# A change to a kernel

A Trainium2 kernel in raw Bass. Each change is traced through the code before it is run; then its result is given, and at the end why.

## The inputs

From the reference program:

~~~python
D_MODEL = 1024
BATCH = 1
SEQ = 512
DEPTH = 1
CHUNK = 64
Q_BLOCK = 128
TOKEN_BLOCK = 128
EPS = 1e-6
SB_HEADS = 8
SB_HEAD_DIM = 64
SB_WIDTH = SB_HEADS * SB_HEAD_DIM
MLA_HEADS = 8
MLA_NOPE_DIM = 64
MLA_ROPE_DIM = 32
MLA_QK_DIM = MLA_NOPE_DIM + MLA_ROPE_DIM
MLA_V_DIM = 64
MLA_Q_RANK = 384
MLA_KV_RANK = 256
MLA_WIDTH = MLA_HEADS * MLA_V_DIM
ROPE_THETA = 10000.0
MIX_WIDTH = SB_WIDTH + MLA_WIDTH
IN_SPLITS = (SB_WIDTH, 2 * SB_WIDTH, 3 * SB_WIDTH,
             3 * SB_WIDTH + MLA_Q_RANK,
             3 * SB_WIDTH + MLA_Q_RANK + MLA_KV_RANK)
IN_PROJ_WIDTH = 3 * SB_WIDTH + MLA_Q_RANK + MLA_KV_RANK + MLA_ROPE_DIM
PEER_HEADS = 8
PEER_N_KEYS = 128
PEER_N_EXPERTS = PEER_N_KEYS * PEER_N_KEYS
PEER_KEY_DIM = 256
PEER_HALF_DIM = PEER_KEY_DIM // 2
PEER_TOPK = 16
HEAD_DIM = 64
N_HEADS = D_MODEL // HEAD_DIM
ML_HEADS = N_HEADS // 4
FOX_HEADS = (N_HEADS - ML_HEADS) // 2
MOBA_HEADS = N_HEADS - ML_HEADS - FOX_HEADS
FOX_W = FOX_HEADS * HEAD_DIM
def setup_inputs(seed=0):
    out = dict(first_inputs(seed))
    for name, value in second_inputs(seed + 1).items():
        if name != "x":
            out[name + "_2"] = value
    return out
def setup_inputs(seed=0):
    import zlib
    import numpy as np
    out = dict(_drawn_inputs(seed))
    spreads = {}
    factors = {'attn_norm': 2.718,
     'cq_norm': 5.819,
     'ckv_norm': 3.772,
     'q_norm': 5.11,
     'k_norm': 5.144,
     'sb_out_norm': 5.322,
     'mla_out_norm': 5.332,
     'ffn_norm': 8.0,
     'peer_w_q': 5.248,
     'peer_sub_keys': 5.24,
     'peer_u': 5.77,
     'peer_v': 5.215,
     'b_ada_2': 7.261,
     'norm1_g_2': 8.0,
     'norm2_g_2': 22.819,
     'fox_f_bias_2': 25.389,
     'fox_q_g_2': 23.049,
     'fox_k_g_2': 25.532,
     'ml_conv_b_2': 64.0,
     'ml_i_bias_2': 64.0,
     'ml_f_bias_2': 43.493,
     'ml_h_g_2': 64.0,
     'moba_q_g_2': 24.601,
     'moba_k_g_2': 22.799,
     'ml_conv_w_2': 6.075}
    for name, (base, spread) in spreads.items():
        noise = np.random.default_rng([zlib.crc32(name.encode()), seed]).standard_normal(out[name].shape)
        drawn = base * np.exp(spread * noise) if base else spread * noise
        out[name] = __import__('jax').numpy.asarray(drawn.astype(out[name].dtype))
    for name, factor in factors.items():
        out[name] = (out[name] * factor).astype(out[name].dtype)
    return out
~~~

## The kernel

This version passes the check below. Parts that the changes do not touch are left out, as marked.

~~~python
from contextlib import ExitStack
import math
import numpy as np
import concourse.bass as bass
import concourse.mybir as mybir
F32 = mybir.dt.float32
F32R = mybir.dt.float32r
BF16 = mybir.dt.bfloat16
I32 = mybir.dt.int32
U32 = mybir.dt.uint32
ALU = mybir.AluOpType
ACT = mybir.ActivationFunctionType
AX = mybir.AxisListType.X
ds = bass.ds
P = 128
T = 512
TB = T // P
D = 1024
KD = D // P
EPS = 1e-6
MASKED = -1e30
SB_H, HD = 8, 64
SB_W = SB_H * HD
MLA_H, NOPE, ROPE, MLA_QK, MLA_V = 8, 64, 32, 96, 64
Q_RANK, KV_RANK = 384, 256
# ... lines 26 to 28 left out
PH, PK, PN, PD = 8, 16, 128, 128
# ... lines 30 to 43 left out
def program(nc, a, out):
    with ExitStack() as ctx:
# ... lines 46 to 52 left out
        psum = [ctx.enter_context(nc.psum_tensor(f"bank{i}", [P, 512], F32)) for i in range(2)]
# ... lines 54 to 58 left out
        hT, hT_r = sb_twin("hT", [P, KD, T])
        ident = sb("ident", [P, P])
# ... lines 61 to 69 left out
        cos = sb("cos", [P, TB, ROPE // 2])
        sin = sb("sin", [P, TB, ROPE // 2])
        GQ, GK = 2, 2 + SM_H
# ... lines 73 to 81 left out
        def view(start, *dims, of=None):
            n = math.prod(dims)
            assert start + n <= ARENA, (start, dims)
            ap = arena[:, start:start + n] if of is None else of[:, :]
            if len(dims) == 2:
                ap = ap.rearrange("p (a b) -> p a b", b=dims[1])
            if len(dims) == 3:
                ap = ap.rearrange("p (a b c) -> p a b c", b=dims[1], c=dims[2])
            return ap
# ... lines 91 to 94 left out
        at, place = 0, {}
# ... lines 96 to 118 left out
        def counts_from_zero(sems):
            with nc.Block() as block:
                @block.gpsimd
                def _(pool):
                    for s in sems:
                        pool.sem_clear(s)
        norm_sems = [sem("norm_" + n) for n in ("squared", "mean_ready", "rstd_ready", "normed", "turned", "evacuated")]
# ... lines 126 to 136 left out
                    def _(sync):
                        loads(sync)
                if pool_part:
                    @block.gpsimd
                    def _(pool):
                        pool_part(pool)
# ... lines 143 to 211 left out
        attention_sems = [sem("att_" + n) for n in ("staged", "q_turned", "k_turned", "q_ready", "k_ready", "scores", "half",
                                           "ready_for_exp", "probs_ready", "probs_turned", "turned_out", "summed", "stored")]
        def attention(tag, kind, heads, K, scratch, stage, q_gain, k_gain, v, dst, mask, kbias=None,
                      decay=None, qk_T=None, loads=None):
# ... lines 216 to 239 left out
                    def _(sync):
                        loads(sync)
# ... lines 242 to 529 left out
        R = 6
        GT = 2 * P
        U_RING, V_RING, DIAG, Q_T, SC = 0, R * D, 2 * R * D, 2 * R * D + R * P, 2 * R * D + R * P + 2 * GT
        W_Q = SC + 2 * PH * 2 * PN
        KEYS_T = W_Q + KD * 2 * PD
        TK = KEYS_T + 2 * PH * PN
        PROJ_SB = TK + 1740
        Q_UP = PROJ_SB + TB * 3 * SB_W
        K_FULL = Q_UP + TB * MLA_H * MLA_QK
        V_ALL = K_FULL + TB * MLA_H * MLA_QK
        assert V_ALL + TB * MLA_H * MLA_V <= 37900
        LAT_W = Q_RANK + KV_RANK + ROPE
# ... lines 542 to 545 left out
        proj_sb, proj_lat = view(PROJ_SB, TB, 3 * SB_W), view(SC, TB, LAT_W)
        w_uq, w_ukv = view(W_Q, Q_RANK // P, MLA_H * MLA_QK), view(W_Q + 2304, KV_RANK // P, MLA_H * (NOPE + MLA_V))
        assert W_Q + 2304 + 2048 <= PROJ_SB
        pe_gain_q, pe_gain_k = view(37900, ROPE), view(37932, ROPE)
# ... lines 550 to 558 left out
        up_loaded = sem("up_loaded")
# ... lines 560 to 567 left out
        angles = sem("angles")
# ... lines 569 to 625 left out
            def _(pe):
                pe.wait_ge(const_ready, 1)
                pe.wait_ge(pos_float, 1)
                nc.tensor.transpose(psum[1][:, 0:TB], pos_rows[:, :], ident[0:TB, 0:TB]).then_inc(pos_turned, 1)
                for i in range(2):
                    nc.tensor.transpose(psum[0][0:SM_H, P + 8 + i:P + 9 + i], bias_row[0:1, i, 0:SM_H], ident[0:1, 0:1])
                pe.wait_ge(vec_loaded, 16 * (len(pieces) + len(small_gains)))
                nc.tensor.transpose(psum[0][:, 0:P], vec_rows[:, :], ident[:, :])
                nc.tensor.transpose(psum[0][:, P:P + 8], small_rows[:, :], ident[0:8, 0:8]).then_inc(vec_turned, 1)
# ... lines 635 to 676 left out
            def _(act):
                act.wait_ge(angles, 2)
                nc.scalar.activation(sin[:, :, :].rearrange("p b j -> p (b j)"), ang[:, 3, :], ACT.Sin)
                nc.scalar.activation(cos[:, :, :].rearrange("p b j -> p (b j)"), ang[:, 4, :], ACT.Sin)
                act.wait_ge(vec_ready, 1)
                c0, n = place["c_2"]
                nc.scalar.activation(silu_c[:, :], vec[:, c0:c0 + n], ACT.Silu)
        norm_T("n1_", x, [(0, D)], rows, hT, gain_cols=lambda k: col("attn_norm", k),
               ready=lambda engine, tb: engine.wait_ge(x_loaded[tb], 16), parts=split_h)
        ADA_TILE = 512
        ADA_TILES = 6 * D // ADA_TILE
# ... lines 688 to 691 left out
        ADA_EARLY = 8
        ada_w = [view((Q_UP if t < ADA_EARLY else ADA0) + t % 2 * KD * ADA_TILE, KD, ADA_TILE) for t in range(ADA_TILES)]
        assert ADA0 + 2 * KD * ADA_TILE <= DIAG and Q_UP + 2 * KD * ADA_TILE <= 37900
        ada_loaded, ada_used = [sem("ada_loaded0"), sem("ada_loaded1")], sem("ada_used")
# ... lines 696 to 698 left out
        def load_ada(sync, t):
            if t % ADA_EARLY >= 2:
                sync.wait_ge(ada_used, t - 1)
            sync.dma_start(ada_w[t], w_ada[:, :, t * ADA_TILE:(t + 1) * ADA_TILE]).then_inc(ada_loaded[t % 2], 16)
# ... lines 703 to 713 left out
        def ada_turn(pe, t):
            pe.wait_ge(ada_used, t + 1)
            for c in range(CHUNKS):
                n = t * CHUNKS + c
                ins = nc.tensor.matmul(ada_ps[:, n:n + 1], ada_sum[t % 4][:, c * P:(c + 1) * P], ones[:, 0:1],
                                       start=True, stop=True)
            ins.then_inc(ada_turned, 1)
        in_summed, in_copied, w_in_split = sem("in_summed"), sem("in_copied"), sem("w_in_split")
        with nc.Block() as block:
            @block.sync
            def _(sync):
# ... lines 725 to 732 left out
                sync.dma_start(w_uq, a["w_uq"][0].rearrange("(k p) n -> p k n", p=P)).then_inc(up_loaded, 16)
                sync.dma_start(w_ukv, a["w_ukv"][0].rearrange("(k p) n -> p k n", p=P)).then_inc(up_loaded, 16)
                sync.wait_ge(gain_loaded, 48)
            @block.tensor
            def _(pe):
                for i, (_, n) in enumerate(in_tiles):
                    parts = w_in_hi[i % 2][n], w_in_lo[i % 2][n]
                    pe.wait_ge(w_in_split, i + 1)
                    for tb in range(TB):
                        m = TB * i + tb
                        if m >= 7:
                            pe.wait_ge(in_copied, m - 6)
# ... lines 745 to 752 left out
            def _(act):
                for i, (c0, n) in enumerate(in_tiles):
                    for tb in range(TB):
                        act.wait_ge(in_summed, TB * i + tb + 1)
                        dst = proj_sb[:, tb, c0:c0 + n] if i < 4 else proj_lat[:, tb, c0 - CQ0:c0 - CQ0 + n]
                        nc.scalar.copy(dst, psum[(TB * i + tb) % 7][:, 0:n]).then_inc(in_copied, 1)
            @block.vector
            def _(dve):
                for i, (_, n) in enumerate(in_tiles):
                    dve.wait_ge(w_in_loaded[i % 2], 16 * (i // 2) + 16)
                    if i >= 2:
                        dve.wait_ge(in_summed, TB * (i - 1))
                    split(dve, w_in[i], w_in_hi[i % 2][n], w_in_lo[i % 2][n]).then_inc(w_in_split, 1)
                    for t in (2 * i - 4, 2 * i - 3):
                        if t >= 0:
                            ada_weigh(dve, t)
        latent = view(0, TB, LAT_W)
        q_up, k_full = view(Q_UP, TB, MLA_H * MLA_QK), view(K_FULL, TB, MLA_H * MLA_QK)
# ... lines 771 to 780 stand in the diff
        rms_q, rms_k = view(708, TB * MLA_H), view(740, TB * MLA_H)
        key_rows, keysT = view(1024, 2 * PH, PD), view(KEYS_T, 2 * PH, PN)
        KQ, KKV = Q_RANK // P, KV_RANK // P
        KPE = Q_RANK + KV_RANK
        def load_late_ada(sync):
            for t in range(ADA_EARLY, ADA_EARLY + 2):
                load_ada(sync, t)
        norm_T("n2_", proj_lat, [(0, Q_RANK), (Q_RANK, KV_RANK)], latent, hT, gain_cols=lambda k: col("cq_norm", k),
               loads=load_late_ada)
        up_summed, up_copied = sem("up_summed"), sem("up_copied")
# ... lines 791 to 926 stand in the diff
        def att_places(group, gap, offsets, sb_kT, mla_kT, sb_qT, mla_qT, s_ps, t_ps, o_ps, k_ps, q_ps, scratch, shared):
            p = Att()
            p.group, p.gap, p.offsets = group, gap, offsets
            p.n_max = 2 * P * (group + 1)
# ... lines 931 to 939 left out
        def due(p, slot, stage):
            at = slot - p.offsets[stage]
            u = at // p.gap
            return u + p.group * UNITS if at % p.gap == 0 and 0 <= u < UNITS else None
        def head_due(p, slot, lead):
            at = slot + lead
            n = at // (2 * p.gap)
            return n + p.group * UNITS // 2 if at % (2 * p.gap) == 0 and 0 <= n < UNITS // 2 else None
# ... lines 948 to 951 left out
        def turn_q(p, pe, head):
            kind, h, _, _, _ = head_bufs(p, head)
            K = MLA_QK if kind else HD
# ... lines 955 to 960 stand in the diff
                ins = nc.tensor.transpose(p.q_ps[0:K, i * P:(i + 1) * P], src, ident[:, :])
            ins.then_inc(q_turned, 1)
        def turn_k(p, pe, head):
            kind, h, _, _, _ = head_bufs(p, head)
            K = MLA_QK if kind else HD
# ... lines 966 to 971 stand in the diff
            ins.then_inc(k_turned, 1)
# ... lines 973 to 979 stand in the diff
                                 scale=gains[0:K, 0:1] if kind else float(HD) ** -0.5).then_inc(q_ready, 1)
# ... lines 981 to 987 stand in the diff
                nc.vector.tensor_scalar(kT[0:K, :], p.k_ps[0:K, 0:p.n_max], gains[0:K, 1:2], None,
                                        ALU.mult).then_inc(k_ready, 1)
            else:
                copy(kT[0:K, :], p.k_ps[0:K, 0:p.n_max]).then_inc(k_ready, 1)
# ... lines 992 to 1002 left out
        def log_one_plus(p, act, u):
# ... lines 1004 to 1013 left out
            nc.scalar.activation(o, o, ACT.Ln, bias=1.0).then_inc(logged, 1)
        def before_exp(p, dve, u):
            kind, h, tb, n = unit_of(p, u)
            s = p.s_ps[u % len(p.s_ps)][:, 0:n]
            if kind:
                dve.wait_ge(scored, u + 1)
                after(dve, probs_ready, u - 1)
                nc.vector.tensor_reduce(peak[:, u % 2:u % 2 + 1], s, AX, ALU.max, negate=True).then_inc(ready_for_exp, 1)
# ... lines 1022 to 1031 left out
        def exponents(p, act, u):
# ... lines 1033 to 1035 left out
            if kind:
                after(act, stored, u - 1)
                nc.scalar.activation(p.probs[:, 0:n], p.s_ps[u % len(p.s_ps)][:, 0:n], ACT.Exp, bias=peak[:, u % 2:u % 2 + 1],
                                     accum_out=total[:, u % 2:u % 2 + 1]).then_inc(probs_ready, 1)
            else:
                nc.scalar.activation(p.probs[:, 0:n], p.work1[:, 0:n], ACT.Exp).then_inc(probs_ready, 1)
# ... lines 1042 to 1050 left out
        def copy_probs(p, engine, copy, u):
            kind, h, tb, n = unit_of(p, u)
            engine.wait_ge(turned, u + 1)
            after(engine, summed, u)
            copy(p.probsT[:, 0:n], p.t_ps[:, 0:n]).then_inc(turned_out, 1)
# ... lines 1056 to 1065 left out
        def store_out(p, engine, copy, u):
            kind, h, tb, n = unit_of(p, u)
            engine.wait_ge(summed, u + 1)
            if kind:
                r = recip[:, u % 2:u % 2 + 1]
                nc.vector.reciprocal(r, total[:, u % 2:u % 2 + 1])
                engine.drain()
                nc.vector.tensor_scalar(rows[:, tb, SB_W + h * HD:SB_W + (h + 1) * HD], p.o_ps, r, None,
                                        ALU.mult).then_inc(stored, 1)
# ... lines 1075 to 1093 stand in the diff
                    turn_probs(att_a, pe, u)
                if (u := due(att_a, slot, 0)) is not None:
                    score(att_a, pe, u)
                if (head := head_due(att_a, slot, 3)) is not None:
                    turn_q(att_a, pe, head)
# ... lines 1099 to 1108 stand in the diff
            for slot in A_SLOTS:
                if (u := due(att_a, slot, 7)) is not None:
                    store_out(att_a, dve, nc.vector.tensor_copy, u)
                if (u := due(att_a, slot, 5)) is not None:
# ... lines 1113 to 1118 stand in the diff
        w_q_of = [view(V_RING + Q * KD * 2 * PD, KD, 2 * PD) if Q < EARLY else view(W_Q, KD, 2 * PD) for Q in range(2 * PH)]
        w_q_early = sem("w_q_early")
# ... lines 1121 to 1123 left out
        def query_at(Q, late=False):
            return (3 if late else 0) if Q == 0 else Q + (Q >= EARLY)
        def load_w_q(sync, Q):
            src = w_q_all[:, :, Q % PH * 2 * PD:(Q % PH + 1) * 2 * PD]
            if Q < EARLY:
                sync.dma_start(w_q_of[Q], src).then_inc(w_q_early, 16)
                return
            if Q == EARLY:
                sync.wait_ge(stored, UNITS)
            else:
                sync.wait_ge(q_summed, 2 * query_at(Q - 1) + 2)
            sync.dma_start(w_q_of[Q], src).then_inc(w_q_loaded, 16)
# ... lines 1136 to 1139 left out
                def _(pe):
                    for k in range(KD):
                        pe.wait_ge(split_w, k + 1)
                        for tb in range(TB):
                            for half in range(2):
                                c = slice(half * 512, (half + 1) * 512)
                                ins = product(psum[4 * half + tb][:, :], h_rows(k, tb),
                                              [part[:, order[k], c] for part in w_parts], k == 0, k == KD - 1)
                            if k == KD - 1:
                                ins.then_inc(summed, 1)
# ... lines 1150 to 1163 left out
        def o1_step(pe, g, banks, tb, k, w, at=None):
            at = k if at is None else at
# ... lines 1166 to 1196 left out
        iota16 = view(TK + 1346, PK)
        iota16_i = view(TK + 1362, PK).bitcast(I32)
# ... lines 1199 to 1207 left out
        iota_ready = sem("iota_ready")
# ... lines 1209 to 1297 left out
        SM_QK = 2 * SM_W
        NG = 36
# ... lines 1300 to 1341 left out
        KFOX, KML = FOX_W // P, ML_W // P
# ... lines 1343 to 1976 left out
        def opening_act(act):
            act.wait_ge(stored, UNITS)
            for s, c in enumerate(HALVES):
                nc.scalar.activation(n3_junk[:, 1, c], rows[:, 1, c], ACT.Square,
                                     accum_out=stat[:, s, 1:2]).then_inc(open_squared, 1)
# ... lines 1982 to 1985 left out
            for k in range(KD):
                act.wait_ge(open_turned, k + 1)
                nc.scalar.activation(hT_of[0][:, k, :], psum[4 + k % 3][:, 0:GT], ACT.Copy,
                                     scale=col("sb_out_norm", k)).then_inc(open_copied, 1)
# ... lines 1990 to 2002 left out
            nc.scalar.activation(rows[:, 1, :], x[:, 1, :], ACT.Square, accum_out=stat[:, 0, 1:2]).then_inc(open_squared, 1)
# ... lines 2004 to 2007 left out
        def opening_dve(dve, choose):
# ... lines 2009 to 2026 left out
            def scale(tb):
# ... lines 2028 to 2032 left out
            nc.vector.scalar_tensor_tensor(out=rows[:, 0, :], in0=x[:, 0, :], scalar=1.0, in1=x[:, 0, :], op0=ALU.mult,
                                           op1=ALU.mult, accum_out=stat[:, 0, 0:1])
# ... lines 2035 to 2040 stand in the diff
            mean(1)
            scale(1)
# ... lines 2043 to 2051 stand in the diff
                    sync.dma_start(w_o_b[i], w_o_all[:, k0:k1, :]).then_inc(w_o_b_loaded, 16)
                for Q in range(PH + 1, 2 * PH):
                    load_w_q(sync, Q)
                    if Q == PH + 2:
# ... lines 2056 to 2062 left out
                sync.dma_start(ml_gain_a, a["ml_h_g_2"].to_broadcast([P, ML_W])).then_inc(ml_gain_loaded, 16)
# ... lines 2064 to 2066 left out
                sync.wait_ge(v_used, pe_count(STEPS * PK - R))
                for i in range(2):
# ... lines 2069 to 2076 stand in the diff
                nc.gpsimd.memset(view(Q_UP, 1536)[HD:, :], 0.0).then_inc(pads_zeroed, 1)
                pool.drain()
# ... lines 2079 to 2112 left out
            def _(pe):
# ... lines 2114 to 2150 left out
                def turn_mixed(k):
# ... lines 2152 to 2155 left out
                    for i, tb in enumerate(B_TBS):
                        ins = nc.tensor.transpose(psum[4 + k % 4][:, i * P:(i + 1) * P], rows[:, tb, k * P:(k + 1) * P],
                                                  ident[:, :])
                    ins.then_inc(b_turned, 1)
                def turn_h(k):
# ... lines 2161 to 2163 left out
                    after(pe, b_copied, KD + k - 3)
                    for i, tb in enumerate(B_TBS):
# ... lines 2166 to 2171 stand in the diff
                    for j in range(PK):
                        in_background(i * PK + j - B0)
# ... lines 2174 to 2182 left out
            def _(act):
# ... lines 2184 to 2189 left out
                def spread(s, j):
# ... lines 2191 to 2195 left out
                    nc.scalar.activation(diag[:, m % R, :], ident[:, :], ACT.Copy,
                                         scale=coef[:, s % 2, j:j + 1]).then_inc(diag_ready, 1)
                def in_background(slot):
# ... lines 2199 to 2210 left out
                    if slot in (BE, BE + 1):
                        tb = 2 + slot - BE
                        act.wait_ge(stored, 2 * UNITS)
                        for s, c0 in enumerate((0, SB_W)):
                            nc.scalar.activation(att_b.work0[:, 0:512], rows[:, tb, c0:c0 + 512], ACT.Square,
                                                 accum_out=stat[:, s, tb:tb + 1]).then_inc(b_squared, 1)
                            act.drain()
                    if slot == BE + 2:
# ... lines 2219 to 2221 left out
                        nc.scalar.activation(rstd[:, :, 2:4], stat[:, :, 2:4], ACT.Exp, scale=-0.5).then_inc(b_rstd, 1)
                    if BE + 5 <= slot < BE + 5 + KD:
                        k = slot - BE - 5
                        act.wait_ge(b_turned, k + 1)
                        nc.scalar.activation(hT_of[1][:, k, :], psum[4 + k % 4][:, 0:GT], ACT.Copy,
                                             scale=col("sb_out_norm", k)).then_inc(b_copied, 1)
                    if slot in (N4_0, N4_0 + 1):
                        tb = 2 + slot - N4_0
                        act.wait_ge(o1_added, tb + 1)
                        nc.scalar.activation(rows[:, tb, :], x[:, tb, :], ACT.Square,
                                             accum_out=stat[:, 0, tb:tb + 1]).then_inc(b_squared, 1)
                    if slot == N4_0 + 2:
                        act.wait_ge(b_mean, 3)
                        nc.scalar.activation(stat[:, 0, 2:4], stat[:, 0, 2:4], ACT.Ln)
                        act.drain()
                        nc.scalar.activation(rstd[:, 0, 2:4], stat[:, 0, 2:4], ACT.Exp, scale=-0.5).then_inc(b_rstd, 1)
                    if N4_0 + 5 <= slot < N4_0 + 5 + KD // 2:
                        for k in range(2 * (slot - N4_0 - 5), 2 * (slot - N4_0 - 5) + 2):
# ... lines 2240 to 2245 stand in the diff
                    for j in range(PK):
                        if i % PH == 0 and j == 0 and 1 <= i // PH < TB:
# ... lines 2248 to 2262 left out
                        if i * PK + j == N5_0:
                            act.wait_ge(y_added, 3)
                            nc.scalar.activation(rows[:, 2, :], x[:, 2, :], ACT.Square, accum_out=stat[:, 0, 2:3]).then_inc(b_squared, 1)
# ... lines 2266 to 2269 left out
            def _(dve):
# ... lines 2271 to 2320 left out
                def dot(s, j):
# ... lines 2322 to 2325 left out
                    nc.vector.scalar_tensor_tensor(out=u_ring[:, n % R, :], in0=u_ring[:, n % R, :], scalar=1.0,
                                                   in1=h_ps[:, :], op0=ALU.mult, op1=ALU.mult,
                                                   accum_out=pre[:, s % 2, j:j + 1]).then_inc(u_used, 1)
# ... lines 2329 to 2377 left out
                def choose(s):
                    for c in range(2):
                        choose_half(s, c)
# ... lines 2381 to 2388 stand in the diff
                    s = i + AHEAD
                    for j in range(PK):
# ... lines 2391 to 2440 left out
            def _(sync):
                for i in range(2, S0):
                    load_b(sync, i)
                for h in range(KT_SLOTS):
                    move_row(sync, h)
            @block.gpsimd
            def _(pool):
                nc.gpsimd.memset(gate_of[1].bias, 0.0)
                nc.gpsimd.memset(conv_q_of[1], 0.0).then_inc(conv_padded, 1)
                pool.drain()
                nc.gpsimd.iota(gate_of[1].bias[0:SM_H, :], [[1, T]], base=0, channel_multiplier=0,
                               allow_small_or_imprecise_dtypes=True).then_inc(places_ready, 1)
# ... lines 2453 to 2568 left out
            def _(sync):
                sync.dma_start(w_out_b[0][:, 0:3, :], w_out_all[:, 0:KFOX, :]).then_inc(w_out_loaded, 16)
                sync.dma_start(w_out_b[0][:, 3:6, :], w_out_all[:, KFOX + KML:KD, :]).then_inc(w_out_loaded, 16)
                sync.dma_start(w_out_b[1], w_out_all[:, KFOX:KFOX + KML, :]).then_inc(w_out_loaded, 16)
                sync.dma_start(ml_gain_b, a["ml_h_g_2"].to_broadcast([P, ML_W])).then_inc(ml_gain_loaded, 16)
                for h in range(KT_SLOTS, SM_H):
                    move_row(sync, h)
            @block.gpsimd
            def _(pool):
                nc.gpsimd.memset(qT_b[HD:HD + 1, :, :], 1.0).then_inc(ones_ready, 1)
# ... lines 2579 to 2593 left out
            def _(act):
                for slot in B_SLOTS:
                    if (u := due2(att2_b, slot, 3)) is not None:
                        exponents2(att2_b, act, u)
                    if (u := due2(att2_b, slot, 1)) is not None:
                        exp_decay2(att2_b, act, u)
                    if (h := head2_due(att2_b, slot, 2)) is not None:
                        copy_q2(att2_b, act, h)
# ... lines 2602 to 2661 left out
            def _(sync):
                for odd in range(2):
                    load_gu(sync, 0, odd)
# ... lines 2665 to 2683 left out
            def _(act):
                gate_square(act, 1)
                for k in range(2):
                    o2_copy(act, 1, k)
                gate_rms(act, 1)
                for k in range(2, KD):
                    o2_copy(act, 1, k)
                for tb in range(2):
                    n6_stat(act, tb)
                n6_root(act, 0)
            @block.vector
            def _(dve):
                gate_reduce(dve, 1)
                gate_apply(dve, 1, ml_gain_b)
                split_gu(dve, 0, 0)
                dve.wait_ge(n6_squared, 2)
                n6_means(dve, 0)
                n6_scale(dve, 0)
                for b in range(2):
                    o2_add(dve, 1, b, psum[2 * b:2 * b + 2])
# ... lines 2704 to 2872 left out
~~~

## The check

Each version is built for the chip and then run in the instruction-level simulator with its race detector on. The run must end, and the outputs must be finite and agree with the reference within bounds. A version can fail by a data race, a semaphore race, a deadlock, NaN or inf, wrong values, a read of memory that it has not written, or a refusal by the build. The simulator fills memory that was never written with NaN and refuses most reads of bytes that still belong to an earlier tile. The race detector takes semaphore waits and drains, with what follows from them, as order. Queue order serves between TensorE's matmuls and transposes, except in the row-tile case below; on another engine it does not order a compute instruction's write after an earlier compute instruction's read, whatever the distance. It also counts as data races, when nothing orders them, two engines on one PSUM bank and 32-partition quadrant, reads included; two matmuls from different row tiles of one tiling mode into one bank and quadrant; and two Pool instructions in which different Q7 cores both read or both write the same 16 partitions, the cores being counted from each operand's start partition. A wait on an engine's compute instruction covers its earlier compute instructions. Most reads of SBUF or PSUM bytes last written under another tensor's name are refused, padding included.

## Change 1, to the kernel above

~~~diff
--- before.py
+++ after.py
@@ -771,10 +771,10 @@
         v_all = view(V_ALL, TB, MLA_H * MLA_V)
         hT_flat = hT[:, :, :].rearrange("p k t -> p (k t)")
         rows_flat = rows[:, :, :].rearrange("p b d -> p (b d)")
-        squares_q = hT_flat[:, 0:3072].rearrange("p (n d) -> p n d", d=MLA_QK)
-        q_pe = hT_flat[:, 3072:4096].rearrange("p (n d) -> p n d", d=ROPE)
-        squares_k = rows_flat[:, 0:2048].rearrange("p (n d) -> p n d", d=NOPE)
-        t_pe = rows_flat[:, 2048:4096].rearrange("p (i n) -> p i n", i=4)
+        squares_q = rows_flat[:, 0:3072].rearrange("p (n d) -> p n d", d=MLA_QK)
+        q_pe = rows_flat[:, 3072:4096].rearrange("p (n d) -> p n d", d=ROPE)
+        squares_k = hT_flat[:, 0:2048].rearrange("p (n d) -> p n d", d=NOPE)
+        t_pe = rows_flat[:, 2048:3072].rearrange("p (i n) -> p i n", i=4)
         k_pe, u_pe, pe_rot = view(0, TB, ROPE), view(128, 4, TB * ROPE // 2), view(384, TB, ROPE)
         ss_q, ss_k, ss_pe = view(512, TB * MLA_H), view(544, TB * MLA_H), view(576, TB)
         pe_junk = view(580, TB, ROPE)
@@ -791,136 +791,139 @@
         keys_loaded = sem("keys_loaded")
         up_tiles = [(w_uq[:, :, i * 384:(i + 1) * 384], 384) for i in range(2)]
         up_tiles += [(w_ukv[:, :, i * 512:(i + 1) * 512], 512) for i in range(2)]
-        with nc.Block() as block:
-            @block.sync
-            def _(sync):
-                sync.dma_start(key_rows, a["peer_sub_keys"][0].rearrange("c h n d -> n (c h) d")).then_inc(keys_loaded, 16)
-                for t in range(ADA_EARLY + 2, ADA_TILES):
-                    load_ada(sync, t)
-            @block.vector
-            def _(dve):
-                for t in range(ADA_EARLY, ADA_TILES):
-                    ada_weigh(dve, t)
-            @block.tensor
-            def _(pe):
-                pe.wait_ge(up_loaded, 32)
-                for i, (w, n) in enumerate(up_tiles):
-                    k0, kt = (0, KQ) if i < 2 else (KQ, KKV)
-                    for tb in range(TB):
-                        m = TB * i + tb
-                        if m >= 6:
-                            pe.wait_ge(up_copied, m - 5)
-                        for k in range(kt):
-                            ins = nc.tensor.matmul(psum[m % 6][:, 0:n], hT[:, k0 + k, tb * P:(tb + 1) * P],
-                                                   w[:, k, :], start=(k == 0), stop=(k == kt - 1))
-                        ins.then_inc(up_summed, 1)
-            @block.scalar
-            def _(act):
-                for i, (_, n) in enumerate(up_tiles):
-                    for tb in range(TB):
-                        m = TB * i + tb
-                        act.wait_ge(up_summed, m + 1)
-                        if i < 2:
-                            nc.scalar.copy(q_up[:, tb, i * 384:(i + 1) * 384], psum[m % 6][:, 0:n]).then_inc(up_copied, 1)
-                            continue
-                        h0 = (i - 2) * 4
-                        heads = psum[m % 6][:, :].rearrange("p (h d) -> p h d", d=NOPE + MLA_V)
-                        k_of = k_full[:, tb, :].rearrange("p (h d) -> p h d", d=MLA_QK)
-                        v_of = v_all[:, tb, :].rearrange("p (h d) -> p h d", d=MLA_V)
-                        nc.scalar.copy(k_of[:, h0:h0 + 4, 0:NOPE], heads[:, :, 0:NOPE])
-                        nc.scalar.copy(v_of[:, h0:h0 + 4, :], heads[:, :, NOPE:]).then_inc(up_copied, 1)
+        def up_sync(sync):
+            sync.dma_start(key_rows, a["peer_sub_keys"][0].rearrange("c h n d -> n (c h) d")).then_inc(keys_loaded, 16)
+            for t in range(ADA_EARLY + 2, ADA_TILES):
+                load_ada(sync, t)
+        def up_dve(dve):
+            for t in range(ADA_EARLY, ADA_TILES):
+                ada_weigh(dve, t)
+        def up_pe(pe):
+            pe.wait_ge(up_loaded, 32)
+            for i, (w, n) in enumerate(up_tiles):
+                k0, kt = (0, KQ) if i < 2 else (KQ, KKV)
+                for tb in range(TB):
+                    m = TB * i + tb
+                    if m >= 6:
+                        pe.wait_ge(up_copied, m - 5)
+                    for k in range(kt):
+                        ins = nc.tensor.matmul(psum[m % 6][:, 0:n], hT[:, k0 + k, tb * P:(tb + 1) * P],
+                                               w[:, k, :], start=(k == 0), stop=(k == kt - 1))
+                    ins.then_inc(up_summed, 1)
+            for t in range(ADA_EARLY, ADA_TILES):
+                ada_turn(pe, t)
+        def up_act(act):
+            for i, (_, n) in enumerate(up_tiles):
+                for tb in range(TB):
+                    m = TB * i + tb
+                    act.wait_ge(up_summed, m + 1)
+                    if i < 2:
+                        nc.scalar.copy(q_up[:, tb, i * 384:(i + 1) * 384], psum[m % 6][:, 0:n]).then_inc(up_copied, 1)
+                        continue
+                    if m == 2 * TB:
+                        act.drain()
+                        nc.scalar.activation(squares_q, q_heads, ACT.Square).then_inc(squared, 1)
+                    h0 = (i - 2) * 4
+                    heads = psum[m % 6][:, :].rearrange("p (h d) -> p h d", d=NOPE + MLA_V)
+                    k_of = k_full[:, tb, :].rearrange("p (h d) -> p h d", d=MLA_QK)
+                    v_of = v_all[:, tb, :].rearrange("p (h d) -> p h d", d=MLA_V)
+                    nc.scalar.copy(k_of[:, h0:h0 + 4, 0:NOPE], heads[:, :, 0:NOPE])
+                    nc.scalar.copy(v_of[:, h0:h0 + 4, :], heads[:, :, NOPE:]).then_inc(up_copied, 1)
         squared, rms_mean, rms_ready = sem("squared"), sem("rms_mean"), sem("rms_ready")
         keys_turned = sem("keys_turned")
-        with nc.Block() as block:
-            q_heads = q_up.rearrange("p b (h d) -> p (b h) d", d=MLA_QK)
-            k_heads = k_full.rearrange("p b (h d) -> p (b h) d", d=MLA_QK)
-            HALF = ROPE // 2
-            NH = TB * MLA_H
-            @block.tensor
-            def _(pe):
-                pe.wait_ge(keys_loaded, 16)
-                for g in range(4):
-                    for i in range(4):
-                        ins = nc.tensor.transpose(psum[g][:, i * PN:(i + 1) * PN], key_rows[:, 4 * g + i, :], ident[:, :])
-                    ins.then_inc(keys_turned, 1)
-                for t in range(ADA_EARLY, ADA_TILES):
-                    ada_turn(pe, t)
-            @block.scalar
-            def _(act):
-                act.preload_act_table_set("natural_log_exp_and_others")
-                nc.scalar.activation(squares_q, q_heads, ACT.Square).then_inc(squared, 1)
-                nc.scalar.activation(squares_k, k_heads[:, :, 0:NOPE], ACT.Square)
-                for tb in range(TB):
-                    ins = nc.scalar.activation(pe_junk[:, tb, :], proj_lat[:, tb, KPE:KPE + ROPE], ACT.Square,
-                                               accum_out=ss_pe[:, tb:tb + 1])
-                ins.then_inc(squared, 1)
-                for i, (ss, rms) in enumerate(((ss_q, rms_q), (ss_k, rms_k))):
-                    act.wait_ge(rms_mean, i + 1)
-                    nc.scalar.activation(ss, ss, ACT.Ln)
-                    act.drain()
-                    nc.scalar.activation(rms, ss, ACT.Exp, scale=-0.5).then_inc(rms_ready, 1)
-                for g in range(4):
-                    act.wait_ge(keys_turned, g + 1)
-                    nc.scalar.copy(keysT[:, 4 * g:4 * g + 4, :].rearrange("p a b -> p (a b)"), psum[g][:, :])
-            @block.vector
-            def _(dve):
-                dve.wait_ge(squared, 1)
-                nc.vector.tensor_reduce(ss_q, squares_q, AX, ALU.add)
-                dve.drain()
-                nc.vector.tensor_scalar(ss_q, ss_q, 1.0 / MLA_QK, EPS, ALU.mult, ALU.add).then_inc(rms_mean, 1)
-                dve.wait_ge(squared, 2)
-                nc.vector.tensor_reduce(ss_k, squares_k, AX, ALU.add)
-                dve.drain()
-                by_head = ss_k.rearrange("p (b h) -> p b h", h=MLA_H)
-                nc.vector.tensor_tensor(by_head, by_head, ss_pe.unsqueeze(2).to_broadcast([P, TB, MLA_H]), ALU.add)
-                dve.drain()
-                nc.vector.tensor_scalar(ss_k, ss_k, 1.0 / MLA_QK, EPS, ALU.mult, ALU.add).then_inc(rms_mean, 1)
-                nc.vector.tensor_tensor(q_pe, q_heads[:, :, NOPE:MLA_QK], pe_gain_q.unsqueeze(1).to_broadcast([P, NH, ROPE]),
+        heads_scaled, keys_roped, keys_copied = angles, in_copied, w_in_split
+        q_heads = q_up.rearrange("p b (h d) -> p (b h) d", d=MLA_QK)
+        k_heads = k_full.rearrange("p b (h d) -> p (b h) d", d=MLA_QK)
+        HALF = ROPE // 2
+        GH = 2 * MLA_H
+        def turn_keys(pe, g):
+            pe.wait_ge(keys_loaded, 16)
+            after(pe, keys_copied, g)
+            for i in range(4):
+                ins = nc.tensor.transpose(psum[6][:, i * PN:(i + 1) * PN], key_rows[:, 4 * g + i, :], ident[:, :])
+            ins.then_inc(keys_turned, 1)
+        def copy_keys(act, g):
+            act.wait_ge(keys_turned, g + 1)
+            nc.scalar.copy(keysT[:, 4 * g:4 * g + 4, :].rearrange("p a b -> p (a b)"), psum[6][:, :]).then_inc(keys_copied, 1)
+        def square_k(act):
+            nc.scalar.activation(squares_k, k_heads[:, :, 0:NOPE], ACT.Square)
+            for tb in range(TB):
+                ins = nc.scalar.activation(pe_junk[:, tb, :], proj_lat[:, tb, KPE:KPE + ROPE], ACT.Square,
+                                           accum_out=ss_pe[:, tb:tb + 1])
+            ins.then_inc(squared, 1)
+        def root_heads(act, i):
+            ss, rms = ((ss_q, rms_q), (ss_k, rms_k))[i]
+            act.wait_ge(rms_mean, i + 1)
+            nc.scalar.activation(ss, ss, ACT.Ln)
+            act.drain()
+            nc.scalar.activation(rms, ss, ACT.Exp, scale=-0.5).then_inc(rms_ready, 1)
+        def sum_q(dve):
+            dve.wait_ge(squared, 1)
+            nc.vector.tensor_reduce(ss_q, squares_q, AX, ALU.add)
+            dve.drain()
+            nc.vector.tensor_scalar(ss_q, ss_q, 1.0 / MLA_QK, EPS, ALU.mult, ALU.add).then_inc(rms_mean, 1)
+        def sum_k(dve):
+            dve.wait_ge(squared, 2)
+            nc.vector.tensor_reduce(ss_k, squares_k, AX, ALU.add)
+            dve.drain()
+            by_head = ss_k.rearrange("p (b h) -> p b h", h=MLA_H)
+            nc.vector.tensor_tensor(by_head, by_head, ss_pe.unsqueeze(2).to_broadcast([P, TB, MLA_H]), ALU.add)
+            dve.drain()
+            nc.vector.tensor_scalar(ss_k, ss_k, 1.0 / MLA_QK, EPS, ALU.mult, ALU.add).then_inc(rms_mean, 1)
+        def turn_q_places(dve, g):
+            q, pe_g, b = q_heads[:, g * GH:(g + 1) * GH, :], q_pe[:, g * GH:(g + 1) * GH, :], slice(2 * g, 2 * g + 2)
+            dve.drain()
+            nc.vector.tensor_tensor(pe_g, q[:, :, NOPE:MLA_QK], pe_gain_q.unsqueeze(1).to_broadcast([P, GH, ROPE]), ALU.mult)
+            dve.drain()
+            x1 = pe_g[:, :, 0:HALF].rearrange("p (b h) d -> p b h d", h=MLA_H)
+            x2 = pe_g[:, :, HALF:ROPE].rearrange("p (b h) d -> p b h d", h=MLA_H)
+            c = cos[:, b, :].unsqueeze(2).to_broadcast([P, 2, MLA_H, HALF])
+            s = sin[:, b, :].unsqueeze(2).to_broadcast([P, 2, MLA_H, HALF])
+            t = [t_pe[:, i, :].rearrange("p (b h d) -> p b h d", h=MLA_H, d=HALF) for i in range(4)]
+            for o, u, w in zip(t, (x1, x2, x1, x2), (c, s, s, c)):
+                nc.vector.tensor_tensor(o, u, w, ALU.mult)
+        def add_q_places(dve, g):
+            q = q_heads[:, g * GH:(g + 1) * GH, :]
+            flat = [t_pe[:, i, :].rearrange("p (n d) -> p n d", d=HALF) for i in range(4)]
+            dve.drain()
+            nc.vector.tensor_tensor(q[:, :, NOPE:NOPE + HALF], flat[0], flat[1], ALU.subtract)
+            nc.vector.tensor_tensor(q[:, :, NOPE + HALF:MLA_QK], flat[2], flat[3], ALU.add)
+        def scale_q(dve, g):
+            q = q_heads[:, g * GH:(g + 1) * GH, :]
+            dve.drain()
+            dve.wait_ge(rms_ready, 1)
+            nc.vector.tensor_tensor(q, q, rms_q[:, g * GH:(g + 1) * GH].unsqueeze(2).to_broadcast([P, GH, MLA_QK]), ALU.mult)
+        def scale_k(dve, g):
+            k = k_heads[:, g * GH:(g + 1) * GH, 0:NOPE]
+            dve.wait_ge(rms_ready, 2)
+            nc.vector.tensor_tensor(k, k, rms_k[:, g * GH:(g + 1) * GH].unsqueeze(2).to_broadcast([P, GH, NOPE]), ALU.mult)
+            dve.drain().then_inc(heads_scaled, 1)
+        def rope_k(pool):
+            nc.gpsimd.tensor_tensor(k_pe, proj_lat[:, :, KPE:KPE + ROPE],
+                                    pe_gain_k.unsqueeze(1).to_broadcast([P, TB, ROPE]), ALU.mult)
+            pool.drain()
+            x1, x2 = k_pe[:, :, 0:HALF], k_pe[:, :, HALF:ROPE]
+            t = [u_pe[:, i, :].rearrange("p (b d) -> p b d", d=HALF) for i in range(4)]
+            for o, u, w in zip(t, (x1, x2, x1, x2), (cos, sin, sin, cos)):
+                nc.gpsimd.tensor_tensor(o, u, w[:, :, :], ALU.mult)
+            pool.drain()
+            nc.gpsimd.tensor_tensor(pe_rot[:, :, 0:HALF], t[0], t[1], ALU.subtract)
+            nc.gpsimd.tensor_tensor(pe_rot[:, :, HALF:ROPE], t[2], t[3], ALU.add)
+            pool.drain()
+            pool.wait_ge(rms_ready, 2)
+            for tb in range(TB):
+                heads = k_full[:, tb, :].rearrange("p (h d) -> p h d", d=MLA_QK)
+                nc.gpsimd.tensor_tensor(heads[:, :, NOPE:MLA_QK], pe_rot[:, tb:tb + 1, :].to_broadcast([P, MLA_H, ROPE]),
+                                        rms_k[:, tb * MLA_H:(tb + 1) * MLA_H].unsqueeze(2).to_broadcast([P, MLA_H, ROPE]),
                                         ALU.mult)
-                dve.drain()
-                x1 = q_pe[:, :, 0:HALF].rearrange("p (b h) d -> p b h d", h=MLA_H)
-                x2 = q_pe[:, :, HALF:ROPE].rearrange("p (b h) d -> p b h d", h=MLA_H)
-                c = cos[:, :, :].unsqueeze(2).to_broadcast([P, TB, MLA_H, HALF])
-                s = sin[:, :, :].unsqueeze(2).to_broadcast([P, TB, MLA_H, HALF])
-                t = [t_pe[:, i, :].rearrange("p (b h d) -> p b h d", h=MLA_H, d=HALF) for i in range(4)]
-                for o, u, w in zip(t, (x1, x2, x1, x2), (c, s, s, c)):
-                    nc.vector.tensor_tensor(o, u, w, ALU.mult)
-                dve.drain()
-                flat = [t_pe[:, i, :].rearrange("p (n d) -> p n d", d=HALF) for i in range(4)]
-                nc.vector.tensor_tensor(q_heads[:, :, NOPE:NOPE + HALF], flat[0], flat[1], ALU.subtract)
-                nc.vector.tensor_tensor(q_heads[:, :, NOPE + HALF:MLA_QK], flat[2], flat[3], ALU.add)
-                dve.drain()
-                dve.wait_ge(rms_ready, 1)
-                nc.vector.tensor_tensor(q_heads, q_heads, rms_q.unsqueeze(2).to_broadcast([P, NH, MLA_QK]), ALU.mult)
-                dve.wait_ge(rms_ready, 2)
-                nc.vector.tensor_tensor(k_heads[:, :, 0:NOPE], k_heads[:, :, 0:NOPE],
-                                        rms_k.unsqueeze(2).to_broadcast([P, NH, NOPE]), ALU.mult)
-            @block.gpsimd
-            def _(pool):
-                nc.gpsimd.tensor_tensor(k_pe, proj_lat[:, :, KPE:KPE + ROPE],
-                                        pe_gain_k.unsqueeze(1).to_broadcast([P, TB, ROPE]), ALU.mult)
-                pool.drain()
-                x1, x2 = k_pe[:, :, 0:HALF], k_pe[:, :, HALF:ROPE]
-                t = [u_pe[:, i, :].rearrange("p (b d) -> p b d", d=HALF) for i in range(4)]
-                for o, u, w in zip(t, (x1, x2, x1, x2), (cos, sin, sin, cos)):
-                    nc.gpsimd.tensor_tensor(o, u, w[:, :, :], ALU.mult)
-                pool.drain()
-                nc.gpsimd.tensor_tensor(pe_rot[:, :, 0:HALF], t[0], t[1], ALU.subtract)
-                nc.gpsimd.tensor_tensor(pe_rot[:, :, HALF:ROPE], t[2], t[3], ALU.add)
-                pool.drain()
-                pool.wait_ge(rms_ready, 2)
-                for tb in range(TB):
-                    heads = k_full[:, tb, :].rearrange("p (h d) -> p h d", d=MLA_QK)
-                    nc.gpsimd.tensor_tensor(heads[:, :, NOPE:MLA_QK], pe_rot[:, tb:tb + 1, :].to_broadcast([P, MLA_H, ROPE]),
-                                            rms_k[:, tb * MLA_H:(tb + 1) * MLA_H].unsqueeze(2).to_broadcast([P, MLA_H, ROPE]),
-                                            ALU.mult)
+                pool.drain().then_inc(keys_roped, 1)
         def after(engine, count, n):
             if n > 0:
                 engine.wait_ge(count, n)
         (pads_zeroed, q_turned, k_turned, q_ready, k_ready, scored, logged, ready_for_exp, probs_ready, turned, turned_out,
          summed, stored) = attention_sems
         opening_sems = [vec_zeroed, const_ready, pos_float, pos_turned, vec_turned, vec_ready]
-        counts_from_zero(attention_sems + norm_sems + opening_sems)
+        counts_from_zero(attention_sems + norm_sems + opening_sems + [heads_scaled, keys_roped, keys_copied])
         UNITS = 4 * SB_H
         class Att:
             pass
@@ -955,6 +958,8 @@
             if p.shared:
                 after(pe, stored, 2 * head - 2)
             after(pe, q_ready, head)
+            if kind:
+                pe.wait_ge(heads_scaled, p.group + 1)
             for i in range(2):
                 tb = 2 * p.group + i
                 src = q_up[:, tb, h * K:(h + 1) * K] if kind else proj_sb[:, tb, h * K:(h + 1) * K]
@@ -966,6 +971,9 @@
             after(pe, k_ready, head)
             if p.shared:
                 after(pe, turned_out, 2 * head - 1)
+            if kind:
+                pe.wait_ge(heads_scaled, p.group + 1)
+                pe.wait_ge(keys_roped, 2 * p.group + 2)
             for tb in range(2 * p.group + 2):
                 src = k_full[:, tb, h * K:(h + 1) * K] if kind else proj_sb[:, tb, SB_W + h * K:SB_W + (h + 1) * K]
                 ins = nc.tensor.transpose(p.k_ps[0:K, tb * P:(tb + 1) * P], src, ident[:, :])
@@ -973,7 +981,7 @@
         def copy_q(p, act, head):
             kind, h, n, qT, _ = head_bufs(p, head)
             K = MLA_QK if kind else HD
-            act.wait_ge(pads_zeroed, p.group + 1)
+            act.wait_ge(pads_zeroed, 3 if p.group else kind + 1)
             act.wait_ge(q_turned, head + 1)
             after(act, scored, 2 * (head - n) + 2)
             nc.scalar.activation(qT[0:K, :], p.q_ps[0:K, 0:GT], ACT.Copy,
@@ -981,7 +989,7 @@
         def copy_k(p, engine, copy, head):
             kind, h, n, _, kT = head_bufs(p, head)
             K = MLA_QK if kind else HD
-            engine.wait_ge(pads_zeroed, p.group + 1)
+            engine.wait_ge(pads_zeroed, 3 if p.group else kind + 1)
             engine.wait_ge(k_turned, head + 1)
             after(engine, scored, 2 * (head - n) + 2)
             if kind:
@@ -1075,19 +1083,22 @@
             else:
                 copy(rows[:, tb, h * HD:(h + 1) * HD], p.o_ps).then_inc(stored, 1)
         hT_of = [hT_flat[:, g * KD * GT:(g + 1) * KD * GT].rearrange("p (k t) -> p k t", t=GT) for g in range(2)]
+        a_pads = hT_flat[:, 3072:4096]
         att_a = att_places(0, 2, (0, 1, 2, 3, 4, 5, 6, 7),
-                           [view(W_Q + i * GT, GT) for i in range(2)], [view(W_Q + 512 + i * GT, GT) for i in range(2)],
-                           [view(W_Q + 1024 + i * GT, GT) for i in range(2)], [view(W_Q + 1536 + i * GT, GT) for i in range(2)],
-                           psum[0:2], psum[2], psum[3][:, 0:HD], psum[4], psum[5], hT_flat[:, 2048:4096], False)
+                           [a_pads[:, i * GT:(i + 1) * GT] for i in range(2)], [view(W_Q + i * GT, GT) for i in range(2)],
+                           [a_pads[:, 512 + i * GT:512 + (i + 1) * GT] for i in range(2)], [view(W_Q + 512 + i * GT, GT) for i in range(2)],
+                           psum[0:2], psum[2], psum[3][:, 0:HD], psum[4], psum[5], view(DIAG, 1024), False)
         att_b = att_places(1, 4, (0, 1, 2, 3, 4, 5, 6, 7),
                            [view(Q_UP, 512)], [view(Q_UP + 512, 512)], [view(Q_UP + 1024, GT)], [view(Q_UP + 1280, GT)],
                            psum[4:5], psum[5], psum[7][:, GT:GT + HD], psum[5], psum[7], hT_flat[:, 2048:4096], True)
         w_o_all = a["w_o"][0].rearrange("(k p) n -> p k n", p=P)
-        w_o_a = [view(SC, 4, D), view(0, 4, D)]
+        w_o_a = [view(SC, 4, D), view(2048, 4, D)]
         w_o_loaded = sem("w_o_loaded")
         A_SLOTS = range(-3, 2 * UNITS + 8)
         def att_a_pe(pe):
             for slot in A_SLOTS:
+                if slot in (0, 4, 8, 12):
+                    turn_keys(pe, slot // 4)
                 if (u := due(att_a, slot, 6)) is not None:
                     sum_values(att_a, pe, u)
                 if (u := due(att_a, slot, 4)) is not None:
@@ -1099,10 +1110,16 @@
                     turn_k(att_a, pe, head)
         def att_a_act(act):
             for slot in A_SLOTS:
+                if slot in (1, 5, 9, 13):
+                    copy_keys(act, slot // 4)
                 if (u := due(att_a, slot, 3)) is not None:
                     exponents(att_a, act, u)
                 if (u := due(att_a, slot, 1)) is not None:
                     log_one_plus(att_a, act, u)
+                if slot == 2:
+                    square_k(act)
+                if slot in (3, 7):
+                    root_heads(act, slot // 4)
                 if (head := head_due(att_a, slot, 2)) is not None:
                     copy_q(att_a, act, head)
         def att_a_dve(dve):
@@ -1113,6 +1130,19 @@
                     copy_probs(att_a, dve, nc.vector.tensor_copy, u)
                 if (u := due(att_a, slot, 2)) is not None:
                     before_exp(att_a, dve, u)
+                if slot == 0:
+                    sum_q(dve)
+                if slot == 5:
+                    sum_k(dve)
+                for g, at in ((0, 2), (1, 18)):
+                    if slot == at:
+                        turn_q_places(dve, g)
+                    if slot == at + 1:
+                        add_q_places(dve, g)
+                    if slot == at + 5:
+                        scale_q(dve, g)
+                    if slot == at + 7:
+                        scale_k(dve, g)
                 if (head := head_due(att_a, slot, 2)) is not None:
                     copy_k(att_a, dve, nc.vector.tensor_copy, head)
         EARLY = 3
@@ -2035,6 +2065,8 @@
             dve.drain()
             mean(0)
             scale(0)
+            dve.wait_ge(iota_ready, 1)
+            nc.vector.tensor_copy(iota16, iota16_i)
             choose(0)
             o1_add(dve, psum[0:2], 1)
             dve.wait_ge(open_squared, 2 + 1)
@@ -2043,9 +2075,15 @@
         with nc.Block() as block:
             @block.sync
             def _(sync):
+                up_sync(sync)
+                sync.wait_ge(ada_used, ADA_TILES)
+                for Q in range(EARLY):
+                    load_w_q(sync, Q)
+                sync.wait_ge(keys_turned, 4)
+                sync.wait_ge(keys_roped, 1)
                 for i in range(2):
                     sync.dma_start(w_o_a[i], w_o_all[:, 4 * i:4 * i + 4, :]).then_inc(w_o_loaded, 16)
-                for Q in range(PH + 1):
+                for Q in range(EARLY, PH + 1):
                     load_w_q(sync, Q)
                 sync.wait_ge(stored, 2 * UNITS)
                 for i, (k0, k1) in enumerate(((0, 6), (6, 8))):
@@ -2069,8 +2107,12 @@
                     load_b(sync, i)
             @block.gpsimd
             def _(pool):
-                nc.gpsimd.memset(view(W_Q, 2048)[HD:, :], 0.0).then_inc(pads_zeroed, 1)
+                nc.gpsimd.memset(a_pads[HD:, :], 0.0).then_inc(pads_zeroed, 1)
                 pool.drain()
+                pool.wait_ge(up_summed, len(up_tiles) * TB)
+                nc.gpsimd.memset(view(W_Q, 1024)[HD:, :], 0.0).then_inc(pads_zeroed, 1)
+                pool.drain()
+                rope_k(pool)
                 nc.gpsimd.iota(iota16_i, [[1, PK]], base=0, channel_multiplier=0).then_inc(iota_ready, 1)
                 pool.drain()
                 pool.wait_ge(q_turned, UNITS // 2)
@@ -2166,6 +2208,8 @@
                         ins = nc.tensor.transpose(psum[4 + k % 4][:, i * P:(i + 1) * P], rows[:, tb, k * P:(k + 1) * P],
                                                   ident[:, :])
                     ins.then_inc(b_turned, 1)
+                up_pe(pe)
+                pe.wait_ge(up_copied, len(up_tiles) * TB - 4)
                 att_a_pe(pe)
                 opening_pe(pe)
                 for i in range(STEPS + 1):
@@ -2240,6 +2284,7 @@
                             act.wait_ge(b_turned, KD + k + 1)
                             nc.scalar.copy(hT_of[1][:, k, :], psum[4 + k % 4][:, 0:GT]).then_inc(b_copied, 1)
                 act.preload_act_table_set("natural_log_exp_and_others")
+                up_act(act)
                 att_a_act(act)
                 opening_act(act)
                 for i in range(STEPS + 1):
@@ -2381,8 +2426,7 @@
                     choose_pairs(s)
                     choose_places(s)
                     choose_experts(s)
-                dve.wait_ge(iota_ready, 1)
-                nc.vector.tensor_copy(iota16, iota16_i)
+                up_dve(dve)
                 att_a_dve(dve)
                 opening_dve(dve, choose)
                 for i in range(STEPS + 1):
~~~

### Trace

1. Hunks in order.
 - Views: `squares_q` and `q_pe` move to `rows_flat` 0:3072 and 3072:4096. `squares_k` moves to `hT_flat` 0:2048. `t_pe` becomes `rows_flat` 2048:3072, four parts of 256.
 - The up-projection block and the head-norm block become functions. `heads_scaled, keys_roped, keys_copied` reuse the semaphores `angles, in_copied, w_in_split`, added to `counts_from_zero`.
 - `turn_q` and `turn_k` gain waits. `copy_q` and `copy_k` get new `pads_zeroed` thresholds.
 - `att_a` places: stick-breaking buffers in `a_pads` (`hT_flat` 3072:4096), MLA buffers in W_Q 0:1024, scratch at DIAG. `w_o_a[1]` moves to arena 2048.
 - The slot loops gain `turn_keys`, `copy_keys`, `square_k`, `root_heads`, and the sum, turn, add and scale steps.
 - The iota16 copy moves into `opening_dve`. Sync, Pool, PE, ACT and DVE call the new functions.

2. PE before attention. `up_pe` reads `hT[:, k0+k, ...]` with k0+k up to 4, so `hT_flat` 0:2560 (T = 512 each). `a_pads` starts at 3072, so the early memset `a_pads[HD:, :]` does not meet the matmul reads. `squares_k` over 0:2048 does overlap them: `square_k` runs on ACT at slot 2, after `up_act`, which waited `up_summed` up to 16. The 16th increment covers earlier PE work, so this write after reads is ordered.

3. PSUM during the handover. `up_pe` uses banks m % 6 for m = 0..15; the last six, m = 10..15, lie in banks 4,5,0,1,2,3. Before `att_a_pe`, PE waits `up_copied` >= 12, which frees m = 0..11, so banks 4 and 5 are copied out. Slot -3 `turn_q` writes bank 5 and `turn_k` writes bank 4 soon after. Could `score` in bank 0 at slot 0 collide with ACT reading m = 12? `score` needs q_ready and k_ready. `copy_q` is on ACT after all `up_act` copies, so q_ready implies they are done. Bank 6 in `turn_keys` at slot 0 is outside the m % 6 range; the ada sums `ada_ps` lie in an unseen bank, probably not 6. `in_tiles` use % 7, so bank 6 belonged to an earlier block and ada needs bank 7. Closed.

4. ACT `up_act`. `squares_q` at m = 8 reads `q_heads` after `act.drain()`; q_up copies m = 0..7 are done. It writes `rows_flat` 0:3072. Rows were used by earlier norms in earlier blocks. `squared` is defined after `up_act` as a closure variable, bound before the call. `q_heads` likewise.

5. DVE `sum_q` at slot 0 waits squared 1, reads `squares_q`, drains, increments rms_mean. ACT `root_heads(0)` at slot 3 waits 1 and gives rms_ready 1. DVE `turn_q_places(0)` at slot 2 writes `q_pe` (rows 3072:3584) and `t_pe` (rows 2048:3072), the latter overlapping `squares_q`: the reduce read is on DVE, with a drain between. The ACT write of `squares_q` is before squared 1. Does `store_out` for unit 0 write rows while `t_pe` is used? Group 0 has tb 0 and 1, so rows 0:2048; `t_pe` is at 2048 up. Unit 0's store at slot 7 goes into rows 0:1024 which held `squares_q`; reduce was read by DVE at slot 0, and `sum_q` drained after. `store_out` on DVE for the first unit is therefore ordered.

6. Does `turn_q_places` write q_up in place while ACT still reads it? `add_q_places` at slot 3 writes columns NOPE:96 of q_heads. ACT `squares_q` read is covered by squared 1. `scale_q(0)` at slot 7 waits rms_ready 1, `scale_k(0)` at slot 9 waits rms_ready 2 and increments heads_scaled to 1 through a drain. Group 1: slots 18, 19, 23, 25. At slot 18 `t_pe` is rewritten: its reads at slot 3 are followed by the drains of `scale_q` and `turn_q_places`.

7. When does PE first ask for heads_scaled? The unit order is unseen: `kind` per head comes from `head_bufs`. If MLA heads alternated with stick-breaking ones, `turn_q` of head 1 comes at slot 1, since head_due with gap 2 gives at = slot+3 = 4. PE would block there on heads_scaled >= 1, produced by DVE at slot 9. DVE by slot 9 needs `copy_probs` of unit 0 at slot 5, which needs PE's `turn_probs` at slot 4: a cycle. If the eight stick-breaking heads come first, head 8 is at slot 29, after scale_k(0) at 9.

8. Which order holds? `copy_q` waits `3 if p.group else kind + 1`, which only orders Pool memsets. UNITS = 32 units per group, 16 heads; units alternate tb. `after(dve, probs_ready, u - 1)` under `kind` and the shared `logged`, `ready_for_exp` counts do not decide it. `store_out` waits and `pool.wait_ge(q_turned, UNITS // 2)` = 16 do not either. `n` in `head_bufs` is the reuse distance, with `after(act, scored, 2 * (head - n) + 2)`. The printed lines leave the order open; the new schedule (`scale_q` only at slot 7, `scale_k` at 9) was plainly laid out for MLA heads coming later. Not guessed further.

9. Pool: memset of `a_pads` gives pads_zeroed 1, then wait up_summed 16, memset `view(W_Q, 1024)[HD:, :]` gives 2. W_Q held `w_uq` (2304 wide), read by `up_pe`; the wait covers it. The later memset for group 1 gives 3, matching threshold 3. It writes `view(Q_UP, 1536)`, after Pool waits q_turned 16, so q_up of group 0 is read; group 1 q_up (tb 2, 3) starts at 2*768 = 1536. Exactly disjoint: 1536. ada buffers for t < 8 at Q_UP were used earlier.
 But does the memset at Q_UP cover DVE writes too? DVE's group-0 writes precede heads_scaled 1, which precedes q_turned through PE. Closed.

10. `rope_k` uses rms_k after rms_ready 2: ACT slot 7, needing sum_k at DVE slot 5, needing squared 2 from ACT slot 2. No Pool instruction that the chain needs sits behind it. Its `u_pe` adds go to [P, ...] operands on all partitions, start 0. `keys_roped` rises once per tb, 4 in all; `turn_k` group 0 waits 2, group 1 waits 4. Each drain covers Pool's share; DVE's k columns 0:64 are covered by heads_scaled 1 for tb 0, 1. Pool reads `cos` and `sin` from earlier blocks.

11. Does `latent` at arena 0, TB*672 = 2688, still matter? It was read by n2 only. `k_pe` 0..128, `pe_junk` 580..708, rms at 708..772, `key_rows` 1024..3072 with R = 6. `load_ada` t = 10, 11 writes ADA0, whose value is unseen; it is asserted to end by DIAG = 12288 and takes 8192, so ADA0 <= 4096. Passing code already held `key_rows` beside these loads. `ada_turn` in `up_pe` waits ada_used up to 12, raised by `up_dve`, which runs first on DVE: no cycle. Its loads of t = 10 wait ada_used 9. `ada_sum[t % 4]` reuse: `ada_weigh(t)` lines are unseen; t = 8..11 reuses slots of 4..7, turned in an earlier block if unseen lines do so.

12. Sync: after ada_used 12, `load_w_q` 0..2 fills V_RING 6144..12288, over the ada space; the DVE reads are covered. Scratch at DIAG 12288..13312: R*P = 768 and Q_T follows at 13056, so scratch spills into Q_T by 256. Q_T is written by the query phase after att_a; SC = 13568 is above 13312. `w_o_a[0]` at SC 4096 wide covers 13568..17664, W_Q = 13568+4096 = 17664. `proj_lat` at SC (2688) is overwritten: readers are Pool `rope_k` first multiply (keys_roped 1 covers) and ACT `square_k` (keys_turned 4 comes at PE slot 12; rms_ready 2, needed by keys_roped, follows ACT). `w_o_a[1]` at 2048..6144 overlaps `key_rows` 2048..3072: the reads are PE's, closed by keys_turned 4. It also overlaps ada from ADA0, done.

13. keysT at KEYS_T = W_Q+2048 = 19712, 2048 wide to 21760. `w_uq` and `w_ukv` span W_Q..W_Q+4352 = 22016, which overlaps; `copy_keys` on ACT follows up_summed 16. Counts: PE `turn_keys(g)` waits keys_copied g; ACT slots 1, 5, 9, 13 come after PE 0, 4, 8, 12. At slot 4 PE needs ACT's slot-1 copy only. `load_w_q(EARLY)` at W_Q waits stored 32. `w_q_of[3]` is 2048 wide, ending at KEYS_T.

14. iota16 at TK+1346: the convert runs after att_a, before `choose(0)`. Pool's iota stays after `rope_k`. TK = 21760, +1346 = 23106, above `w_ukv`'s end 22016, so no clash. The clear of reused semaphores: `counts_from_zero` is its own block after their last users, and `angles`, `in_copied`, `w_in_split` are not waited on later in printed lines.

15. `up_sync` is the first use of keys_loaded; key_rows DMA overwrites latent, finished in the n2 blocks. hT 3072:4096 from norm1 was read by the in-projection earlier. The old ACT table preload stays before `up_act`; Copy and Square need no separate wait.

16. Weighing: no certain fault appears. The chief risk is the unseen head order of step 7, then unseen ada banks. The riskiest new access is the in-place scaling of q_up and k_full under PE's transposes, closed by `pe.wait_ge(heads_scaled, p.group + 1)` and `keys_roped`. A pass is expected.

Verdict before the run: it passes the check (chance of passing: 66 in 100).

### Result

The version passed the check.

## Why change 1 passed

A near version failed with a data race:

~~~text
PsumBankConflict: PSUM bank conflict (core 0): PE WRITE(bank5) and the earlier Activation READ(bank5) both use PSUM bank 5, partitions 0-31, and nothing orders them: the earlier instruction is Activation instruction #67 and engine PE is only synchronized with Activation instructions through #63.
Prior Instruction I-10053 : ACT TensorCopy out=[dt.float32@arena_set+37324:[[38000, 128], [1, 256]]] in=[dt.float32@bank5_set+64:[[512, 128], [128, 4], [1, 64]]]  update:S[up_copied]++1
[cut]
~~~

From that version to this one:

~~~diff
--- before.py
+++ after.py
@@ -2210,4 +2210,5 @@
                     ins.then_inc(b_turned, 1)
                 up_pe(pe)
+                pe.wait_ge(up_copied, len(up_tiles) * TB - 4)
                 att_a_pe(pe)
                 opening_pe(pe)
~~~

The handover of banks 4 and 5 could most easily have broken. `up_pe` cycles `psum[m % 6]` for m = 0 to 15, so banks 4 and 5 last hold m = 10 and 11, and banks 0 to 3 hold m = 12 to 15. `att_a` then uses `psum[4]` as `k_ps` and `psum[5]` as `q_ps`. Its first transposes wait on nothing that implies ACT has emptied those banks. Inside `up_pe`, the last wait on `up_copied` (m = 15) asks for 10, which covers m = 0 to 9 only; the later waits in `ada_turn` are on `ada_used`, which the DVE's weighing raises.

The line `pe.wait_ge(up_copied, len(up_tiles) * TB - 4)` raises this to 12, so m = 10 and 11 are copied first. Banks 0 to 3 need no such line, as the pass shows. The likely cover is that `score`, whose lines are left out, waits for `q_ready`, raised on ACT after every copy of `up_act`; `score` writes banks 0 and 1, and the writes to banks 2 and 3 come later in PE's queue.

The near version lacks that line. Its message names the ACT copy of bank 5 at +64 into arena 37324, which is `V_ALL` (35788) plus 3 × 512: tb 3, m = 11. ACT #67 is that copy, and #63 is m = 9's, two copies per m. The PE write is not named; it is likely the first `turn_q`.

The rule is in the message and on the Trainium skill's PSUM page: a TensorE write and a ScalarE read of one bank and quadrant must be ordered.

On a chip. No chip run of this version is shown, and a pass in the simulator leaves that open.

The trace in hindsight. The forecast was right. Step 3 decided it: it found banks 4 and 5 last used by m = 10 and 11, the wait for 12 that frees them, and `q_ready` as the cover for bank 0, an argument that serves banks 1 to 3 as well. Step 16 nevertheless named the scaling under the transposes as the riskiest access, though the near version broke at step 3's place.

Steps 7 and 8 rested on the left-out head order. The pass settles that this order causes no deadlock on `heads_scaled`. Step 3's "probably not 6" for `ada_ps` was a guess, and step 11 left `ada_weigh` unseen; the simulator reported no conflict at either.

To carry over. When two blocks merge and the barrier between them goes, list for each PSUM bank the last read by the old loop and the first write by the new one, and check that a wait which the writing engine passes before that write, in the old loop, between the two or in the new one, reaches that read, directly or through a later count as `q_ready` does here.
